# A change to a kernel

A Trainium2 kernel in Tile for eight cores. Each change is traced through the code before it is run; then its result is given, and at the end why.

## The inputs

From the reference program:

~~~python
D_MODEL = 2048
BATCH = 1
SEQ = 512
DEPTH = 2
D_FOURIER = D_MODEL // 4
FOURIER_GROUP = 128
N_FOURIER_GROUPS = D_FOURIER // FOURIER_GROUP
D_DIFF = D_MODEL // 2
DIFF_HEAD_DIM = 128
DIFF_HALF_DIM = DIFF_HEAD_DIM // 2
N_DIFF_HEADS = D_DIFF // DIFF_HEAD_DIM
D_GMLP = D_MODEL - D_FOURIER - D_DIFF
GMLP_GROUP = 128
N_GMLP_GROUPS = D_GMLP // GMLP_GROUP
CHUNK = 128
SPLIT_SIZES = (D_FOURIER, D_FOURIER, D_DIFF, D_DIFF, D_DIFF, D_DIFF, D_GMLP, D_GMLP, D_GMLP)
D_IN = sum(SPLIT_SIZES)
N_BUCKETS = 32
MAX_DISTANCE = 128
Q_BLOCK = 128
EPS = 1e-6
kernel_name = "hybrid_fourier_diffattn_sgu_encoder"
_drawn_inputs = setup_float32
def setup_float32(seed: int = 0) -> dict:
    key = jax.random.key(0)
    ks = jax.random.split(key, 13)
    nrm = jax.random.normal
    x = nrm(ks[0], (BATCH, SEQ, D_MODEL), jnp.float32)
    w_in = nrm(ks[1], (DEPTH, D_MODEL, D_IN), jnp.float32) * D_MODEL ** -0.5
    pre_gain = 1.0 + 0.02 * nrm(ks[2], (DEPTH, D_MODEL), jnp.float32)
    post_gain = 1.0 + 0.02 * nrm(ks[3], (DEPTH, D_MODEL), jnp.float32)
    w_fourier = nrm(ks[4], (DEPTH, D_FOURIER, D_FOURIER), jnp.float32) * D_FOURIER ** -0.5
    lambda_qk = 0.1 * nrm(ks[5], (DEPTH, 4, DIFF_HALF_DIM), jnp.float32)
    diff_out_gain = 1.0 + 0.02 * nrm(ks[6], (DEPTH, D_DIFF), jnp.float32)
    sg_v_gain = 1.0 + 0.02 * nrm(ks[7], (DEPTH, D_GMLP), jnp.float32)
    w_spatial = nrm(ks[8], (DEPTH, N_GMLP_GROUPS, CHUNK, CHUNK), jnp.float32) * CHUNK ** -0.5
    b_spatial = 1.0 + 0.02 * nrm(ks[9], (DEPTH, N_GMLP_GROUPS, CHUNK), jnp.float32)
    w_out = nrm(ks[10], (DEPTH, D_MODEL, D_MODEL), jnp.float32) * D_MODEL ** -0.5
    rel_bias = 0.5 * nrm(ks[11], (N_BUCKETS, N_DIFF_HEADS), jnp.float32)
    return {"x": x, "w_in": w_in, "pre_gain": pre_gain, "post_gain": post_gain,
            "w_fourier": w_fourier, "lambda_qk": lambda_qk, "diff_out_gain": diff_out_gain,
            "sg_v_gain": sg_v_gain, "w_spatial": w_spatial, "b_spatial": b_spatial,
            "w_out": w_out, "rel_bias": rel_bias}
def setup_float32(seed=0):
    import zlib
    import numpy as np
    out = dict(_drawn_inputs(seed))
    spreads = {}
    factors = {}
    for name, (base, spread) in spreads.items():
        noise = np.random.default_rng([zlib.crc32(name.encode()), seed]).standard_normal(out[name].shape)
        drawn = base * np.exp(spread * noise) if base else spread * noise
        out[name] = __import__('jax').numpy.asarray(drawn.astype(out[name].dtype))
    for name, factor in factors.items():
        out[name] = (out[name] * factor).astype(out[name].dtype)
    return out
def setup_inputs():
    return {k: jnp.asarray(v).astype(jnp.bfloat16) for k, v in setup_float32(0).items()}
~~~

## The kernel

This version passes the check below. Parts that the changes do not touch are left out, as marked.

~~~python
import math
import numpy as np
# ... lines 3 to 8 stand in the diff
ALU = mybir.AluOpType
# ... lines 10 to 38 stand in the diff
    bf = ml_dtypes.bfloat16
    n = np.arange(128)
    ang = 2 * np.pi * ((n[:, None] * n[None, :]) % 128) / 128
    cg, sg = np.cos(ang), np.sin(ang)
    cs = [np.concatenate([cg[:, h * 64:h * 64 + 64], -sg[:, h * 64:h * 64 + 64]], 1) for h in range(2)]
    rel = np.arange(1024) - 511
    a = np.abs(rel)
    large = 8 + np.array([int(np.floor(8 * math.log2(max(v, 1) / 8) / 4 + 1e-9)) if v >= 8 else 0 for v in a])
    bucket = np.where(rel > 0, 16, 0) + np.where(a < 8, a, np.minimum(large, 15))
    onehot = np.zeros((128, 1024))
    onehot[bucket[:1023], np.arange(1023)] = 1.0
    kc = np.concatenate([np.eye(128), cs[0], cs[1]], 1).astype(bf)
    oh = onehot[:32].astype(bf)
    selb = np.zeros((24, 3, 128), np.float32)
    for n, w in enumerate((1.0, 2.0, 1.0)):
        selb[n::3, n] = w
    s = np.arange(512)
    sang = 2 * np.pi * ((s[:, None] * s[None, :]) % 512) / 512
    dft = np.concatenate([np.cos(sang[:128]), np.sin(sang[:128])], 1).astype(bf)
    own = np.kron(np.eye(4), np.ones((2, 2))).astype(np.float32)
    return kc, oh, dft, selb.reshape(24, 384).astype(bf), own.reshape(64)
def kernel(tc, ins, outs):
    nc = tc.nc
    kc_np, oh_np, dft_np, selb_np, own_np = _consts()
    kc_d = nc.inline_tensor(kc_np, name="kconst")
    oh_d = nc.inline_tensor(oh_np, name="ohconst")
    selb_d = nc.inline_tensor(selb_np, name="selbconst")
    own_d = nc.inline_tensor(own_np, name="ownconst")
    dft_d = nc.inline_tensor(dft_np, name="dftconst")
    pid = nc.sync.partition_id()
    gpid = nc.gpsimd.partition_id()
    x = ins["x"]
    w_in, w_out = ins["w_in"], ins["w_out"]
    with (
        tc.sbuf_pool(name="const", bufs=1) as cp,
        tc.sbuf_pool(name="work", bufs=2) as wp,
        tc.psum_pool(name="ps", bufs=1) as pp,
        tc.tile_pool(name="dram", bufs=1, space=bass.MemoryType.DRAM) as dp,
    ):
        def ct(shape, dt, name, tag=None, bufs=1):
            return cp.tile(shape, dt, name=name, tag=tag or name, bufs=bufs)
        def pmm(shape=(128, 512), dt=F32, tag="mm"):
            return pp.tile(list(shape), dt, name="p" + tag, tag=tag, bufs={"mm": 3, "lg": 2, "z": 2, "o": 1}[tag])
        kc = ct([128, 384], BF, "kc")
        stg = ct([16, 128], BF, "stg")
        nc.scalar.dma_start(out=kc[:], in_=kc_d[:, :])
        nc.scalar.dma_start(out=stg[:], in_=ins["pre_gain"][0].rearrange("(k p) -> k p", p=128))
        nc.scalar.preload_act_table_set("natural_log_exp_and_others")
        ident = kc[:, 0:128]
        xt = ct([128, 4, 2048], BF, "xt", tag="big")
        xv = x[0].rearrange("(t p) d -> p t d", p=128)
        for t in range(4):
            nc.sync.dma_start(out=xt[:, t, :], in_=xv[:, t, :])
        pid = nc.sync.partition_id()
        W, Wo = [], []
        for l in range(2):
            share = {"vu1": "wq0", "g21": "wtk0", "bg1": "wk0"}
            W.append({n: ct([128, 16, 256 if n == "tk" else 128], BF, f"w{n}{l}", tag=share.get(f"{n}{l}"))
                      for n in ("k", "tk", "q", "vu", "g2", "bg")})
            Wo.append(ct([128, 2, 8, 256], BF, f"wo{l}"))
# ... lines 99 to 103 left out
        def pace(d, n):
            if len(paced) >= n:
                behind(d, paced[-n])
            while hold:
                behind(d, hold.pop())
            paced.append(d)
        def load_cols(dst, l, col, n):
            v = w_in[l].rearrange("(t p) c -> p t c", p=128)
            m = (n // 64) * (1 + l)
            for h in range(m):
                k = slice(h * 16 // m, (h + 1) * 16 // m)
                pace(nc.sync.dma_start(out=dst[:, k, :], in_=v[:, k, bass.ds(col, n)]), 3 + l)
        def load_w(l, names):
            w = W[l]
            for n in names:
                if n in ("q", "k", "bg"):
                    load_cols(w[n], l, pid * 128 + {"q": 1024, "k": 2048, "bg": 4096}[n], 128)
                elif n == "tk":
                    v = w_in[l].rearrange("(t p) c -> p t c", p=128)
                    for h in range(2):
                        k = slice(h * 8, h * 8 + 8)
                        pace(nc.sync.dma_start(out=w[n][:, k, 0:128], in_=v[:, k, bass.ds(pid * 128 + 3072, 128)]), 3 + l)
                        pace(nc.sync.dma_start(out=w[n][:, k, 128:192], in_=v[:, k, bass.ds(pid * 64, 64)]), 3 + l)
                        pace(nc.sync.dma_start(out=w[n][:, k, 192:256], in_=v[:, k, bass.ds(pid * 64 + 5632, 64)]), 3 + l)
                elif n == "vu":
                    load_cols(w[n][:, :, 0:64], l, pid * 64 + 5120, 64)
                else:
                    load_cols(w[n][:, :, 0:64], l, pid * 64 + 512, 64)
                    load_cols(w[n][:, :, 64:128], l, pid * 64 + 6144, 64)
        def load_wo(l):
            o = w_out[l]
            col = bass.ds(pid * 256, 256)
# ... lines 136 to 145 left out
        pace(nc.sync.dma_start(out=xown[:], in_=xv[:, :, bass.ds(pid * 256, 256)]), 3)
# ... lines 147 to 150 left out
        oh = ct([32, 1024], BF, "oh", tag="fin")
# ... lines 152 to 193 left out
        ss0 = ct([128, 4], F32, "ss0")
        def sumsq(t, e):
            sq = W[1]["k" if e is nc.scalar else "tk"][:].rearrange("p k c -> p (k c)")[:, 0:2048]
            if e is nc.scalar:
                e.activation(sq, xt[:, t, :], ACT.Square, accum_out=ss0[:, t:t + 1])
            else:
                e.scalar_tensor_tensor(sq, xt[:, t, :], 1.0, xt[:, t, :], op0=ALU.mult, op1=ALU.mult, accum_out=ss0[:, t:t + 1])
        def prep_x(s):
            xp = []
            for b in range(4):
                ps = pmm((128, 4, 256), BF, tag="z" if b < 2 else "lg")
                for u in range(2):
                    for d in range(4):
                        dd = b * 4 + d
                        nc.tensor.transpose(ps[:, d, u * 128:(u + 1) * 128], xt[:, 2 * s + u, dd * 128:(dd + 1) * 128], ident)
                xp.append(ps)
            for b in range(4):
                for d in range(4):
                    dd = b * 4 + d
                    if b % 2 == 0:
                        nc.vector.tensor_scalar(xT[s][:, dd, :], xp[b][:, d, :], pv[:, dd:dd + 1], None, op0=ALU.mult)
                    else:
                        nc.scalar.activation(xT[s][:, dd, :], xp[b][:, d, :], ACT.Copy, scale=pv[:, dd:dd + 1])
        relbb = ct([32, 128], BF, "relbb")
        xss = ct([128, 512], F32, "xss")
        def coll(stream, outs_):
            return tc.collective(replica_groups=GROUPS, shared_outs=outs_, sems=len(outs_), stream=stream)
        def bc(cc, i, dst, src, pat="R p f -> S p R f"):
            inc = cc.remote_dma_broadcast_einops(dst, src, remote_sem=cc.sems[i], repeat=pat)
            cc.wait_inc(cc.sems[i], inc, acquire=[dst])
        ov = outs[0][0].rearrange("(t p) (r f) -> p t r f", p=128, r=8)
        qT, kT, v, a, vs, vg, vu, gt, uvg, sown, yg, tk = ({} for _ in range(12))
        for l in range(2):
            qT[l] = ct([128, 512], BF, f"qT{l}", tag="qT")
            kT[l] = ct([128, 512], BF, f"kT{l}", tag="kT")
            tk[l] = ct([128, 4, 256], BF, f"tk{l}", tag="tk")
            v[l], a[l], vs[l] = tk[l][:, :, 0:128], tk[l][:, :, 128:192], tk[l][:, :, 192:256]
            vg[l] = ct([128, 4, 64], BF, f"vg{l}", tag="vg")
            vu[l] = ct([128, 512], BF, f"vu{l}", tag="vu")
            gt[l] = ct([128, 2, 2, 256], BF, f"gt{l}", tag="gt")
            sown[l] = ct([128, 4], F32, f"sown{l}", tag="sown")
            uvg[l] = ct([128, 8, 512], BF, f"uvg{l}", tag="big")
            yg[l] = [[ct([128, 8, 256], BF, f"yg{l}{s}{h}", tag=f"yg{s}{h}") for h in range(2)] for s in range(2)]
        def feat(n, l, s, mid=None):
            ps = pmm((128, 256))
            for k in range(16):
                if mid and k in mid:
                    mid[k]()
                nc.tensor.matmul(ps[:], W[l][n][:, k, :], hT(l, k, s), start=(k == 0), stop=(k == 15))
            return ps
        def sl(s):
            return slice(s * 256, (s + 1) * 256)
        def p_k(l, s, mid=None):
            ps = feat("k", l, s, mid)
            nc.vector.tensor_tensor(kT[l][:, sl(s)], ps[:], rbc[l][:, sl(s)], op=ALU.mult)
        def p_q(l, s, mid=None):
            ps = feat("q", l, s, mid)
            nc.vector.scalar_tensor_tensor(qT[l][:, sl(s)], ps[:], 0.125, rbc[l][:, sl(s)], op0=ALU.mult, op1=ALU.mult)
        def p_tok(l, s):
            for t in (2 * s, 2 * s + 1):
                ps = pmm((128, 256))
                o = (t % 2) * 128
                for k in range(16):
                    nc.tensor.matmul(ps[:], hT(l, k, s)[:, o:o + 128], W[l]["tk"][:, k, :], start=(k == 0), stop=(k == 15))
                rt = rtok[l][:, t:t + 1]
                nc.vector.tensor_scalar(tk[l][:, t, :], ps[:], rt, None, op0=ALU.mult)
        def order(*e):
            r = tc.manual_schedule(engines={getattr(mybir.EngineType, n) for n in e})
            r.__enter__()
# ... lines 263 to 273 stand in the diff
        NM = 0.1315
        def feat_ops(n, l, s, deps):
            key = f"{n}{l}{s}"
            for h in range(2):
                def fn(h=h):
                    if h == 0:
                        psn(key)
                    for k in range(8 * h, 8 * h + 8):
                        nc.tensor.matmul(X[key][:], W[l][n][:, k, :], hT(l, k, s), start=(k == 0), stop=(k == 15))
                op(f"{key}.{h}", "PE", 8 * NM, deps + ([f"ld{n}"] if l and n != "k" else [] if l else [f"ld0{n}"]) if h == 0 else [f"{key}.0"], fn, alloc=[("mm", key)] if h == 0 else [])
            return key
        def q_ops(l, s):
            key = feat_ops("q", l, s, [f"hg{s}", f"ssp{s}"] if l else [])
            op(f"qev{l}{s}", "DVE", .34, [key + ".1"] + [f"rbc{s}" if l else f"rb0{s}"], lambda: nc.vector.scalar_tensor_tensor(
                qT[l][:, sl(s)], X[key][:], 0.125, rbc[l][:, sl(s)], op0=ALU.mult, op1=ALU.mult), free=[key])
        def k_ops(l, s):
            key = feat_ops("k", l, s, [f"hg{s}", f"ssp{s}"] if l else [])
            op(f"kev{l}{s}", "DVE", .34, [key + ".1", f"rbc{s}" if l else f"rb0{s}"], lambda: nc.vector.tensor_tensor(
                kT[l][:, sl(s)], X[key][:], rbc[l][:, sl(s)], op=ALU.mult), free=[key])
        def tok_ops(l, s):
            for t in (2 * s, 2 * s + 1):
                key = f"tok{l}{t}"
                for h in range(2):
                    def fn(h=h, key=key, o=(t % 2) * 128):
                        if h == 0:
                            psn(key)
                        for k in range(8 * h, 8 * h + 8):
                            nc.tensor.matmul(X[key][:], hT(l, k, s)[:, o:o + 128], W[l]["tk"][:, k, :], start=(k == 0), stop=(k == 15))
                    op(f"{key}.{h}", "PE", 8 * NM, ([f"hg{s}", f"rtp{s}", "ldtk"] if l else ["ld0tka"]) if h == 0 else [f"{key}.0"] + ([] if l else ["ld0tk"]), fn, alloc=[("mm", key)] if h == 0 else [])
                op(f"tkev{l}{t}", "DVE", .4, [key + ".1", f"rtok{s}" if l else f"rt0{s}"], lambda t=t, key=key: nc.vector.tensor_scalar(
                    tk[l][:, t, :], X[key][:], rtok[l][:, t:t + 1], None, op0=ALU.mult), free=[key])
        def vu_ops(l, s):
            L = f"{l}{s}"
            key = f"vu{L}"
            deps = [f"hg{s}", f"ssp{s}"] if l else []
            for h in range(2):
                def fn(h=h):
                    if h == 0:
                        psn(key, shape=(128, 128))
                    for k in range(8 * h, 8 * h + 8):
                        for u in range(2):
                            nc.tensor.matmul(X[key][64 * u:64 * u + 64, :], W[l]["vu"][:, k, 0:64], hT(l, k, s)[:, u * 128:(u + 1) * 128],
                                             start=(k == 0), stop=(k == 15))
                op(f"{key}.{h}", "PE", .55, deps + ["ldvu" if l else "ld0vu"] if h == 0 else [f"{key}.0"], fn, alloc=[("mm", key)] if h == 0 else [])
            def ev():
                for u in range(2):
                    ts = slice((2 * s + u) * 128, (2 * s + u + 1) * 128)
                    nc.vector.tensor_tensor(vu[l][64:128, ts], X[key][64 * u:64 * u + 64, :], rbc[l][64 * u:64 * u + 64, ts], op=ALU.mult)
            op("vuev" + L, "DVE", .42, [key + ".1", f"rbc{s}" if l else f"rb0{s}"], ev, free=[key])
            def vg_():
                for t in (2 * s, 2 * s + 1):
                    nc.vector.scalar_tensor_tensor(vg[l][:, t, :], vs[l][:, t, :], srs[l][:, t:t + 1], vgain[:, l, :], op0=ALU.mult, op1=ALU.mult)
            op("vg" + L, "DVE", .4, [f"vrs{l}", "ld0ws"], vg_)
        def vnorm_ops(l, s):
            def jv_():
                for t in (2 * s, 2 * s + 1):
                    jv = wp.tile([128, 64], BF, name="jv")
                    nc.vector.scalar_tensor_tensor(jv[:], vs[l][:, t, :], 1.0, vs[l][:, t, :], op0=ALU.mult, op1=ALU.mult, accum_out=sown[l][:, t:t + 1])
            op(f"jv{l}{s}", "DVE", .28, [f"tkev{l}{t}" for t in (2 * s, 2 * s + 1)], jv_)
        def vnorm2_ops(l):
# ... lines 334 to 337 left out
            op(f"vadd{l}", "DVE", .35, [f"sv{l}", "ld0ws"], vadd)
# ... lines 339 to 342 left out
        def gate_ops(l, s, h):
# ... lines 344 to 346 left out
            key = feat_ops(n, l, s, [f"hg{s}", f"ssp{s}"] if l else [])
            def ev():
                nc.vector.tensor_tensor(g, X[key][:], rbc[l][:, sl(s)], op=ALU.mult)
                X["xc" + L] = wp.tile([128, 256], F32, name="xc", tag="f5", bufs=3)
                nc.vector.tensor_scalar(X["xc" + L][:], g, -40.0, None, op0=ALU.max)
            op("gev" + L, "DVE", .67, [key + ".1"] + [f"rbc{s}" if l else f"rb0{s}"], ev, free=[key], alloc=[("xc", "xc" + L)])
# ... lines 353 to 358 left out
            op("gex" + L, "ACT", 1.2, ["gev" + L], ex, alloc=[("sg", "sg" + L)], free=["xc" + L])
# ... lines 360 to 363 left out
            op("gg" + L, "DVE", .53 if h == 0 else .2, ["gex" + L] + ([f"vuev{l}{s}"] if h == 0 else []), g2_, free=["sg" + L])
        def attn_ops(l, i):
# ... lines 366 to 374 left out
            op("qk" + L, "PE", .37, [f"qev{l}{s}"] + kd, qk_, alloc=[("lg", f"lg{L}0"), ("lg", f"lg{L}1")])
            for c in range(2):
                def ttr(c=c):
# ... lines 378 to 380 left out
                    nc.vector.tensor_tensor_reduce(nl[:, c, :], X[f"lg{L}{c}"][:], tb[:, 384 - 128 * i:896 - 128 * i], -1.0, 3e38, ALU.add, ALU.min, nm[:, c:c + 1])
                op(f"ttr{L}{c}", "DVE", .61, ["qk" + L, "tbl"] + ([f"ttr{L}0"] if c else []), ttr, free=[f"lg{L}{c}"], alloc=[] if c else [("nl", "nl" + L)])
# ... lines 383 to 387 left out
                op(f"ex{L}{c}", "ACT", .71, [f"ttr{L}{c}"] + ([f"ex{L}0"] if c else []), ex, alloc=[] if c else [("p", "p" + L)], free=["nl" + L] if c else [])
# ... lines 389 to 394 left out
            op("dg" + L, "DVE", .6, [f"ex{L}1", "lam"], dg_, alloc=[("dg", "dg" + L)])
# ... lines 396 to 401 left out
            op("wt" + L, "PE", .53, ["dg" + L], wt_, alloc=[("lg", "wt" + L)], free=["p" + L, "dg" + L])
# ... lines 403 to 405 left out
            op("wts" + L, "ACT", .48, ["wt" + L], wts_, alloc=[("wts", "wts" + L)], free=["wt" + L])
# ... lines 407 to 411 left out
            op("pv" + L, "PE", .27, ["wts" + L] + [f"tkev{l}{t}" for t in range(4)] + ([f"pv{l}{i - 1}"] if u else []), pv_,
               alloc=[] if u else [("o", f"o{l}{s}")], free=["wts" + L])
        def y_ops(l, s):
# ... lines 415 to 423 left out
            op("yacp" + L, "PE", 1.45, ["vg" + L, f"gev{L}0", f"u{l}", f"small{l}"], yac_, alloc=[("mm", "yac" + L)])
# ... lines 425 to 427 left out
            op("yacv" + L, "DVE", .34, ["yacp" + L, f"gg{L}0"], yacv, free=["yac" + L])
# ... lines 429 to 432 left out
            op("sqb" + L, "ACT", .27, pvs, sqb_, free=["o" + L])
            def so_():
                nc.tensor.matmul(psn("bso" + L)[:], ones_bf[:], X["sqb" + L][:], start=True, stop=True)
            op("bso" + L, "PE", .14, ["sqb" + L], so_, alloc=[("mm", "bso" + L)])
# ... lines 437 to 439 left out
            op("og" + L, "DVE", .4, pvs + [f"gg{L}1", "lam"], og_, free=["o" + L])
# ... lines 441 to 443 left out
            op("ro" + L, "ACT", .82, ["bso" + L], ro_, free=["bso" + L])
# ... lines 445 to 447 left out
            op("ybv" + L, "DVE", .34, ["og" + L, "ro" + L], yb_)
        def out_ops(l, s):
            L = f"{l}{s}"
            tag = "lg" if (l, s) == (1, 1) else "z"
            for h in range(2):
                for j in range(2):
                    def fn(h=h, j=j):
# ... lines 455 to 461 left out
                    op(f"out{L}{h}{j}", "PE", 8 * NM, [("yac", "yb")[h] + L] + ["ldwo" if l else "ld0wo"] + ([f"out{L}0{j}"] if h else []), fn,
                       alloc=[] if h else [(tag, f"z{L}{j}")])
        def chain_ops(s):
# ... lines 465 to 470 left out
            for j in range(2):
                op(f"zsq{s}{j}", "ACT", .27, [f"out{L}1{j}"], lambda j=j: nc.scalar.activation(alloc_()[:, 0, j, :], X[f"z{L}{j}"][:], ACT.Square))
                op(f"zx{s}{j}", "DVE", .34, [f"out{L}1{j}", "resid"], lambda j=j: nc.vector.tensor_tensor(alloc_()[:, 1, j, :], X[f"z{L}{j}"][:], x1s(j), op=ALU.mult))
# ... lines 474 to 477 left out
            op(f"stp{s}", "PE", .54, [f"zsq{s}0", f"zsq{s}1", f"zx{s}0", f"zx{s}1", "pv2"], b_, alloc=[("mm", f"stp{s}")])
# ... lines 479 to 483 left out
            op(f"s1{s}", "DVE", .8, [f"stp{s}"], s1_, free=[f"stp{s}"])
        def chain2_ops(s):
# ... lines 486 to 490 left out
            op(f"rzp{s}", "PE", .28, [f"st{s}"], c1, alloc=[("mm", f"rzp{s}")])
# ... lines 492 to 494 left out
            op(f"rz{s}", "ACT", .82, [f"rzp{s}"], rz_, free=[f"rzp{s}"])
            def xg_():
# ... lines 497 to 499 left out
                for j in range(2):
                    INS["xg", s] = nc.vector.tensor_tensor(xg[:, j, :], xg[:, j, :], xg0[:, j, sl(s)], op=ALU.add)
            op(f"xg{s}", "DVE", 1.2, [f"rz{s}", "resid"], xg_)
            def x1_():
                for j in range(2):
                    zt = wp.tile([128, 256], F32, name="zt")
                    nc.vector.scalar_tensor_tensor(zt[:], X[f"z{L}{j}"][:], pv[:, 18 + j:19 + j], X["rz", s][:], op0=ALU.mult, op1=ALU.mult)
                    nc.vector.tensor_tensor(x1[:, j, sl(s)], x1[:, j, sl(s)], zt[:], op=ALU.add)
            op(f"x1{s}", "DVE", 1.7, [f"rz{s}", f"zx{s}0", f"zx{s}1", f"xg{s}"], x1_, free=[f"z{L}0", f"z{L}1"])
            def e_():
                p = psn(f"ssp{s}", shape=(128, 2, 256))
                for n in range(2):
                    for h in range(2):
                        nc.tensor.matmul(p[:, n, :], selb[:, 1 + n, :], ST[s][:, h, :], start=(h == 0), stop=(h == 1))
            op(f"ssp{s}", "PE", .56, [f"st{s}", f"rzp{s}"], e_, alloc=[("mm", f"ssp{s}")])
            r1 = rbc[1][:, sl(s)]
            def rb_():
                p, rz = X[f"ssp{s}"], X["rz", s]
                nc.vector.tensor_tensor(r1, p[:, 1, :], rz[:], op=ALU.mult)
                nc.vector.tensor_tensor(r1, r1, p[:, 0, :], op=ALU.add)
                nc.vector.tensor_tensor(r1, r1, rz[:], op=ALU.mult)
                nc.vector.tensor_tensor(r1, r1, xss[:, sl(s)], op=ALU.add)
                nc.vector.tensor_scalar(r1, r1, 0.0, None, op0=ALU.max)
            op(f"rb{s}", "DVE", 2.1, [f"ssp{s}", f"rz{s}"], rb_, free=[f"ssp{s}"])
            op(f"rbc{s}", "ACT", .85, [f"rb{s}"], lambda: rsq(r1, r1, 1.0 / 2048))
            def rt_():
                p = psn(f"rtp{s}", shape=(128, 2))
                for u in range(2):
                    t = 2 * s + u
                    nc.tensor.matmul(p[:, u:u + 1], rbc[1][0:1, t * 128:(t + 1) * 128], ones_f[0:1, 0:1], start=True, stop=True)
            op(f"rtp{s}", "PE", .4, [f"rbc{s}"], rt_, alloc=[("mm", f"rtp{s}")])
            op(f"rtok{s}", "DVE", .07, [f"rtp{s}"], lambda: nc.vector.tensor_copy(rtok[1][:, 2 * s:2 * s + 2], X[f"rtp{s}"][:]), free=[f"rtp{s}"])
            for j in range(2):
                def tr(j=j):
                    p = psn(f"xt{s}{j}")
                    for u in range(2):
                        t = 2 * s + u
                        nc.tensor.transpose(p[:, u * 128:(u + 1) * 128], x1[:, j, t * 128:(t + 1) * 128], identf[:])
                op(f"xt{s}{j}", "PE", .27, [f"x1{s}"], tr, alloc=[("mm", f"xt{s}{j}")])
                op(f"x1t{s}{j}", "DVE", .34, [f"xt{s}{j}", "x1tfree"], lambda j=j: nc.vector.tensor_copy(
                    x1t[:, 2 * s:2 * s + 2, j * 128:(j + 1) * 128], X[f"xt{s}{j}"][:].rearrange("p (t f) -> p t f", t=2)), free=[f"xt{s}{j}"])
        SZ = [wp.tile([128, 2], F32, name=f"sz{s}", bufs=1) for s in range(2)]
        RZT = [wp.tile([128, 2], F32, name=f"rzt{s}", bufs=1) for s in range(2)]
        fin = [ct([128, 2, 256], BF, f"fin{s}") for s in range(2)]
        def fsq_ops(s):
            for u in range(2):
                def fsq(u=u):
                    junk = wp.tile([128, 256], BF, name="jz")
                    nc.scalar.activation(junk[:], X[f"z1{s}{u}"][:], ACT.Square, accum_out=SZ[s][:, u:u + 1])
                op(f"fsq{s}{u}", "ACT", .36, [f"out1{s}1{u}"], fsq)
        def fin_ops(s, us, dep):
            n = us.stop - us.start
            r = RZT[s][:, us]
            key = f"{s}{us.start}"
            def parts():
                return szg0[:].rearrange("p r t -> p t r") if s == 0 else szg1[:, us.start:us.stop]
            op("frs" + key, "DVE", .09, [dep], lambda: nc.vector.reduce_sum(r, parts(), axis=AX.X))
            op("frz" + key, "ACT", .43, ["frs" + key], lambda: rsq(r, r, 1.0 / 2048))
            for u in range(us.start, us.stop):
                def ff(u=u):
                    zt = wp.tile([128, 256], F32, name="ztt")
# ... lines 561 to 567 stand in the diff
                CC["cc"] = CC["cm"].__enter__()
            return op("open" + name, "Pool", .1, after, fn, lat=0.0)
        def closed(name, after):
            return op("close" + name, "Pool", .05, after, lambda: CC["cm"].__exit__(None, None, None), lat=0.0)
        def send(name, dep, opening, i, dst, src, dma, pat="R p f -> S p R f", wait=0.7):
            return op(name, "Pool", .05, [dep, opening], lambda: bc(CC["cc"], i, dst(), src(), pat), dma=dma, lat=wait)
        uv = {}
        def uv_ops(l, last):
            def d_():
                p = psn(f"uv{l}", shape=(128, 512))
                for h in range(2):
                    for t in range(4):
                        nc.tensor.matmul(p[64 * h:64 * h + 64, :], a[l][:, t, :], dft[:, h, t, :], start=(t == 0), stop=(t == 3))
            op(f"dft{l}", "PE", 1.2, [f"tkev{l}{t}" for t in range(4)] + ([] if l else ["dftx1", "dftx2", "dftx3"]), d_, alloc=[("mm", f"uv{l}")])
            def c_():
                uv[l] = ct([128, 512], BF, f"uv{l}", tag="uv")
                INS['uvc', l] = nc.vector.tensor_copy(uv[l][:], X[f"uv{l}"][:])
            op(f"uvc{l}", "DVE", .6, [f"dft{l}"], c_, free=[f"uv{l}"])
            for s in range(2):
                vnorm_ops(l, s)
            o = opened(f"u{l}", lambda: [uvg[l][:], svg[l][:]], "u", last)
            op(f"jv{l}", "Pool", .02, [f"jv{l}0", f"jv{l}1"], lambda: None, lat=0.0)
            send(f"sv{l}", f"jv{l}", o, 1, lambda: svg[l][:], lambda: sown[l][:], .02)
            send(f"u{l}", f"uvc{l}", o, 0, lambda: uvg[l][:], lambda: uv[l][:], 2.91)
            vnorm2_ops(l)
            return [closed(f"u{l}", [f"u{l}", f"sv{l}"])]
        def ycoll_ops(l, s, last):
            o = opened(f"y{l}{s}", lambda: [yg[l][s][h][:] for h in range(2)], s, last)
            send(f"yac{l}{s}", f"yacv{l}{s}", o, 0, lambda: yg[l][s][0][:], lambda: X[f"yact{l}{s}"][:], 1.46)
            send(f"yb{l}{s}", f"ybv{l}{s}", o, 1, lambda: yg[l][s][1][:], lambda: X[f"ybt{l}{s}"][:], 1.46)
            return [closed(f"y{l}{s}", [f"yac{l}{s}", f"yb{l}{s}"])]
        def ccoll_ops(s, last):
            stv = lambda: ST[s][:].rearrange("p h f -> p (h f)")
            hgv = lambda: hg[s][:].rearrange("p r j f -> p r (j f)")
            def outs_():
                ST[s] = wp.tile([24, 2, 256], BF, name="st")
                return [stv(), hgv()]
            o = opened(f"c{s}", outs_, s, last)
            send(f"st{s}", f"s1{s}", o, 0, stv, lambda: X["s1", s][:].rearrange("p h f -> p (h f)"), .07, pat="R p f -> S (R p) f", wait=.8)
            chain2_ops(s)
            send(f"hg{s}", f"xg{s}", o, 1, hgv, lambda: X["xg", s][:].rearrange("p j f -> p (j f)"), 2.91)
            return [closed(f"c{s}", [f"st{s}", f"hg{s}"])]
        ST, INS = {}, {}
        prep = []
        SQE = nc.vector
        ARRIVE = dict(k=11.9, tka=15.8, tk=19.3, q=23.2, xown=33.5, dft=24.5, vu=25.4, g2=28.3, bg=31.2, ws=20.3, lqk=20.2)
        done = order("PE", "DVE", "Activation", "Pool")
        sumsq(0, nc.scalar)
        prep_x(0)
        nc.vector.tensor_copy(relbb[:], relb[:].to_broadcast([32, 128]))
        sumsq(1, SQE)
        drow = ct([128, 1024], BF, "drow", tag="rz")
        dscr = dp.tile([128, 1024], BF, name="dscr")
        tb = ct([128, 896], BF, "tb")
        rel = [pmm() for h in range(2)]
        for h in range(2):
            nc.tensor.matmul(rel[h][:], relbb[:], oh[:, h * 512:(h + 1) * 512], start=True, stop=True)
# ... lines 625 to 628 left out
        def dftx(t):
            for r in range(4):
                for h in range(2):
                    m = (t * r + (0, 3)[h]) % 4
                    src, sign = ((0, 1.0), (1, -1.0), (0, -1.0), (1, 1.0))[m]
                    nc.vector.tensor_scalar(dft[:, h, t, r:512:4], dft[:, src, 0, r:512:4], sign, None, op0=ALU.mult)
        for n, t in ARRIVE.items():
            op("ld0" + n, "in " + n, t, [], lambda: None, lat=0.0)
        for t in range(1, 4):
            op(f"dftx{t}", "DVE", 1.04, ["ld0dft"], lambda t=t: dftx(t))
# ... lines 639 to 643 left out
        def sml():
            small_loads(1)
            gq.dma_start(out=pg1[:], in_=ins["post_gain"][1, bass.ds(gpid * 256, 256)].partition_broadcast(128))
        op("tbl", "Pool", 6.0, [], tb_, lat=2.0)
        def norm_ops(s):
            ts = slice(2 * s, 2 * s + 2)
            if s:
                op("sq2", "ACT", 1.9, [], lambda: sumsq(2, nc.scalar))
                op("sq3", "DVE", 2.2, [], lambda: sumsq(3, SQE))
            op(f"ss{s}", f"in ss{s}", 0.0 if s else 10.8, ["sq2", "sq3"] if s else [], lambda: None, lat=0.0)
            op(f"rt0{s}", "ACT", .43, [f"ss{s}"], lambda: rsq(rtok[0][:, ts], ss0[:, ts], 1.0 / 2048))
            dg2 = []
            def dgx_():
                for u in range(2):
                    dg2.append(wp.tile([128, 128], F32, name="dgx", tag="dgx", bufs=4))
                    nc.vector.tensor_scalar(dg2[u][:], identf[:], ss0[:, 2 * s + u:2 * s + u + 1], None, op0=ALU.mult)
            op(f"dgx{s}", "DVE", .4, [f"ss{s}"], dgx_)
# ... lines 661 to 664 left out
            op(f"rp{s}", "PE", .52, [f"dgx{s}"], rp_, alloc=[("o", f"rp{s}")])
            op(f"rb0{s}", "ACT", .82, [f"rp{s}"], lambda: rsq(rbc[0][:, sl(s)], X[f"rp{s}"][:], 1.0 / 2048), free=[f"rp{s}"])
            op(f"xss{s}", "DVE", .33, [f"rp{s}"], lambda: nc.vector.tensor_copy(xss[:, sl(s)], X[f"rp{s}"][:]), free=[f"rp{s}"])
        sel = ct([128, 2, 2, 3], BF, "sel")
        op("pv2p", "PE", .12, [], lambda: nc.tensor.transpose(psn("pv2", shape=(128, 6), dt=BF)[:], stg2[:], ident[0:6, 0:6]), alloc=[("mm", "pv2")])
        def pv2_():
            nc.vector.tensor_copy(pv[:, 16:22], X["pv2"][:])
# ... lines 672 to 677 left out
        op("pv2", "DVE", .5, ["pv2p"], pv2_, free=["pv2"])
        wsT, pq = {}, {}
        def small_ops(l):
            def a_():
                nc.tensor.transpose(psn(f"sma{l}", shape=(128, 128), dt=BF)[:], ws[:, l, :], ident)
            op(f"sma{l}", "PE", .12, ["sml" if l else "ld0ws"], a_, alloc=[("mm", f"sma{l}")])
            def at():
                wsT[l] = ct([128, 128], BF, f"wsT{l}")
                nc.vector.tensor_copy(wsT[l][:], X[f"sma{l}"][:])
            op(f"wsT{l}", "DVE", .13, [f"sma{l}"], at, free=[f"sma{l}"])
# ... lines 688 to 691 left out
            op(f"smb{l}", "PE", .28, ["sml" if l else "ld0ws"], b_, alloc=[("mm", f"smb{l}")])
# ... lines 693 to 695 left out
            op(f"small{l}", "ACT", .48, [f"smb{l}", f"wsT{l}"], bt, free=[f"smb{l}"])
        x1 = ct([128, 2, 512], F32, "x1")
        xg0 = ct([128, 2, 512], BF, "xg0")
        x1t = ct([128, 4, 256], F32, "x1t", tag="x1t")
        def resid_ops():
            for j in range(2):
# ... lines 702 to 705 left out
                op(f"xo{j}", "PE", .3, ["ld0xown"], tr, alloc=[("mm", f"xo{j}")])
                op(f"x1c{j}", "DVE", .6, [f"xo{j}"], lambda j=j: nc.vector.tensor_copy(x1[:, j, :], X[f"xo{j}"][:]))
                op(f"xgc{j}", "DVE", .4, [f"x1c{j}", "pv2"], lambda j=j: nc.vector.tensor_scalar(xg0[:, j, :], X[f"xo{j}"][:], pv[:, 16 + j:17 + j], None, op0=ALU.mult), free=[f"xo{j}"])
            op("resid", "DVE", 0.0, ["xgc0", "xgc1", "lam"], lambda: None, lat=0.0)
            op("x1tfree", "DVE", 0.0, ["resid"], lambda: None, lat=0.0)
        lprod = ct([128, 2, 2, 64], F32, "lprod")
        lsum = ct([128, 2, 2], F32, "lsum")
        lexp = ct([128, 2, 2], F32, "lexp")
# ... lines 714 to 716 left out
        def lam_ops():
            def a_():
                nc.vector.tensor_tensor(lprod[:], lqk[:, :, 0:4:2, :], lqk[:, :, 1:4:2, :], op=ALU.mult)
                nc.vector.reduce_sum(lsum[:], lprod[:], axis=AX.X)
            op("lsum", "DVE", .8, ["ld0lqk"], a_)
            op("lexp", "ACT", .1, ["lsum"], lambda: nc.scalar.activation(lexp[:], lsum[:], ACT.Exp))
            def b_():
                nc.vector.tensor_tensor(neglam[:], lexp[:, :, 1], lexp[:, :, 0], op=ALU.subtract)
                for l in range(2):
                    li = 0.8 - 0.6 * math.exp(-0.3 * l)
                    nc.vector.tensor_scalar(neglam[:, l:l + 1], neglam[:, l:l + 1], -li, None, op0=ALU.add)
                    nc.vector.tensor_scalar(gl[:, l:l + 1], pv[:, 20 + l:21 + l], 1.0 - li, None, op0=ALU.mult)
                nc.vector.tensor_tensor(pgg[:], pv[:, 16:18], pv[:, 18:20], op=ALU.mult)
            op("lam", "DVE", .6, ["lexp", "pv2"], b_)
# ... lines 731 to 738 left out
        def ldwo0():
            hold.append(INS['uvc', 0])
            load_wo(0)
        def loads(deps, hold_, l_):
            for i, n in enumerate(l_):
                def fn(i=i, n=n):
                    if i == 0:
                        hold.append(INS[hold_])
                    load_wo(1) if n == "wo" else load_w(1, [n])
                    if i == len(l_) - 1:
                        while hold:
                            hold.pop()
                op("ld" + n, "SP", 0.0, deps if i == 0 else [f"ld{l_[i - 1]}"], fn, dma={"tk": 4.6, "wo": 4.6, "vu": 1.6}.get(n, 3.1), lat=1.0)
        last = uv_ops(0, [])
        op('ld0wo', 'SP', 0.0, ['uvc0'], ldwo0, dma=3.2, lat=0.0)
        op('ld1k', 'SP', 0.0, ['sq2', 'sq3', 'ld0wo'], lambda: load_w(1, ['k']), lat=0.0)
        last = [op('sml', 'Pool', 3.6, last, sml, lat=3.0)]
        for s in range(2):
            q_ops(0, s)
            vu_ops(0, s)
            gate_ops(0, s, 0)
            gate_ops(0, s, 1)
            attn_ops(0, 2 * s)
            attn_ops(0, 2 * s + 1)
            y_ops(0, s)
        small_ops(1)
        last = ycoll_ops(0, 0, last)
        loads(["ybv00"], ("yb", 0, 0), ["tk", "q"])
        out_ops(0, 0)
        chain_ops(0)
        last = ccoll_ops(0, last)
        loads(["s10"], ("s1", 0), ["vu"])
        loads(["xg0"], ("xg", 0), ["g2"])
        last = ycoll_ops(0, 1, last)
        loads(["ybv01"], ("yb", 0, 1), ["bg", "wo"])
        out_ops(0, 1)
        chain_ops(1)
        last = ccoll_ops(1, last)
        for s in range(2):
            k_ops(1, s)
            tok_ops(1, s)
        last = uv_ops(1, last)
        for s in range(2):
            q_ops(1, s)
            vu_ops(1, s)
            gate_ops(1, s, 0)
            gate_ops(1, s, 1)
            attn_ops(1, 2 * s)
            attn_ops(1, 2 * s + 1)
            y_ops(1, s)
        last = ycoll_ops(1, 0, last)
        szg0 = wp.tile([128, 8, 2], F32, name="szg0", bufs=1)
        szg1 = wp.tile([128, 2, 8], F32, name="szg1", bufs=1)
        FG = []
        y1 = yg[1][1]
        def tail_outs():
            FG.extend(ct([128, 8, 512] if s == 0 else [128, 2, 8, 256], BF, f"fing{s}", tag=f"xT{s}") for s in range(2))
            return [y1[0][:], y1[1][:], szg0[:], szg1[:, 0], szg1[:, 1], FG[0][:], FG[1][:, 0], FG[1][:, 1]]
        gates = [f"{n}1{s}.1" for n in ("k", "q", "vu", "g2", "bg") for s in range(2)] + [f"tok1{t}.1" for t in range(4)]
        o = opened("t", tail_outs, "t", last + gates)
        send("yac11", "yacv11", o, 0, lambda: y1[0][:], lambda: X["yact11"][:], 1.46)
        send("yb11", "ybv11", o, 1, lambda: y1[1][:], lambda: X["ybt11"][:], 1.46)
        out_ops(1, 0)
        fsq_ops(0)
        op("szs0", "Pool", .02, ["fsq00", "fsq01"], lambda: None, lat=0.0)
# ... lines 804 to 810 stand in the diff
        fsq_ops(1)
# ... lines 812 to 824 stand in the diff
~~~

## The check

Each version is built for the chip and then run in the instruction-level simulator with its race detector on. The run must end, and the outputs must be finite and agree with the reference within bounds. A version can fail by a data race, a semaphore race, a deadlock, NaN or inf, wrong values, a read of memory that it has not written, or a refusal by the build. The simulator fills memory that was never written with NaN and refuses most reads of bytes that still belong to an earlier tile. Tile gives a tile its slot at its first write; tiles of one tag take their slots in the order in which the code first writes them, while other ready work may be reordered; a deadlock over slots is found when the kernel is built. The race detector takes semaphore waits and drains, with what follows from them, as order. Queue order serves between TensorE's matmuls and transposes, except in the row-tile case below; on another engine it does not order a compute instruction's write after an earlier compute instruction's read, whatever the distance. It also counts as data races, when nothing orders them, two engines on one PSUM bank and 32-partition quadrant, reads included; two matmuls from different row tiles of one tiling mode into one bank and quadrant; and two Pool instructions in which different Q7 cores both read or both write the same 16 partitions, the cores being counted from each operand's start partition. A wait on an engine's compute instruction covers its earlier compute instructions. Most reads of SBUF or PSUM bytes last written under another tensor's name are refused, padding included.

## Change 1, to the kernel above

~~~diff
--- before.py
+++ after.py
@@ -3,6 +3,8 @@
 import ml_dtypes
 import concourse.bass as bass
 from concourse import mybir
+from concourse.libnrt import PhysicalAddress, get_dma_mask_from_physical
+from concourse.replica_groups import logical_to_physical_core_id
 BF = mybir.dt.bfloat16
 F32 = mybir.dt.float32
 ACT = mybir.ActivationFunctionType
@@ -10,29 +12,6 @@
 AX = mybir.AxisListType
 GROUPS = [list(range(8))]
 EPS = 1e-6
-ORDER = """
-ld0ws ld0lqk ld0k ld0bg ld0vu ld0q ld0xown ld0tka ld0tk ss0 ld0g2 ld0dft tbl k01.0 dgx0 k00.0 sq3 k00.1 sq2 openu0
-rp0 tok02.0 xss0 rb00 ss1 dgx1 k01.1 rt01 kev00 rt00 rp1 rb01 xss1 tok02.1 kev01 lsum tok01.0 tkev02 lexp tok03.0
-tok03.1 tok00.0 tkev03 jv01 tok00.1 dftx2 tok01.1 dftx3 tkev00 tkev01 dftx1 q00.0 jv00 dft0 jv0 sv0 pv2p q00.1 uvc0
-pv2 u0 ld0wo qev00 lam qk00 g200.0 vadd0 ttr000 vrs0 bg00.0 ex000 ttr001 vg01 ex001 qk01 vg00 smb0 ttr010 g200.1
-closeu0 sml dg00 ex010 bg00.1 ttr011 gev000 ex011 wt00 gev001 ld1k vu00.0 gex000 dg01 sma0 vu00.1 wsT0 wts00 wt01
-vuev00 small0 pv00 gg000 gex001 yacp00 wts01 gg001 yacv00 sma1 openy00 pv01 wsT1 q01.0 yac00 sqb00 og00 bso00 q01.1
-ro00 xo0 ybv00 out0001 qev01 yb00 ldtk x1c0 qk02 xgc0 out0000 ttr020 ttr021 ex020 xo1 out0010 closey00 openc0 x1c1
-ex021 xgc1 out0011 zsq00 dg02 resid zx00 wt02 zsq01 zx01 x1tfree stp0 wts02 qk03 s10 g201.0 ttr030 st0 ldvu ldq
-g201.1 ex030 ttr031 rzp0 ex031 gev010 vu01.0 rz0 vu01.1 dg03 yacp01 vuev01 gex010 xg0 wt03 gg010 pv02 hg0 ldg2
-wts03 bg01.0 x10 pv03 bg01.1 sqb01 yacv01 bso01 ssp0 gev011 ro01 rb0 smb1 gex011 q10.0 closec0 openy01 yac01 small1
-q10.1 gg011 rbc0 og01 vu10.0 ybv01 rtp0 qev10 yb01 ldbg rtok0 g210.0 out0100 out0101 closey01 openc1 out0111
-out0110 zx11 zsq11 vu10.1 zsq10 zx10 g210.1 ldwo vuev10 stp1 gev100 bg10.0 s11 gex100 bg10.1 st1 gg100 tok10.0
-gev101 tok10.1 gex101 rzp1 tkev10 k10.0 gg101 rz1 k10.1 xg1 xt01 ssp1 kev10 hg1 x1t01 tok11.0 rb1 xt00 tok11.1
-x1t00 rbc1 x11 k11.0 closec1 openu1 tkev11 k11.1 jv10 rtp1 kev11 tok13.0 rtok1 tok13.1 qk11 tkev13 tok12.0 ttr110
-ttr111 ex110 tok12.1 ex111 qk10 tkev12 bg11.0 ttr100 dg11 ex100 dft1 jv11 ttr101 jv1 sv1 q11.0 uvc1 ex101 vadd1 u1
-q11.1 dg10 vrs1 vg11 wt10 vg10 wt11 wts10 qev11 bg11.1 wts11 qk12 gev111 pv10 pv11 closeu1 ttr120 openy10 yacp10
-sqb10 gex111 og10 ttr121 bso10 ex120 vu11.0 gg111 yacv10 vu11.1 ro10 yac10 qk13 vuev11 ex121 g211.0 ybv10 ttr130
-yb10 g211.1 dg12 ex130 ttr131 out1000 gev110 ex131 out1001 gex110 closey10 opent dg13 out1010 gg110 wt13 fsq00
-yacp11 wts13 wt12 yacv11 out1011 wts12 yac11 pv12 fsq01 pv13 xt10 og11 sqb11 szs0 szg0 xt11 x1t10 bso11 x1t11 ro11
-out1100 frs00 frz00 ybv11 out1101 ff01 yb11 ff00 ffs0 fg0 out1111 out1110 fsq11 szg11 fsq10 szg10 frs11 outA1 frz11
-outA0 frs10 ff11 frz10 ff10 fg11 fg10 outB1 outB0 closet
-""".split()
 def input_shard_spec():
     return {}
 def _consts():
@@ -263,11 +242,73 @@
             return lambda: r.__exit__(None, None, None)
         ops, SLOTS = {}, {"mm": 3, "lg": 2, "z": 2, "o": 1, "nl": 2, "p": 2, "dg": 2, "wts": 2, "xc": 3, "sg": 3, "sq": 1}
         X = {}
-        def op(name, eng, dur, deps, fn, alloc=(), free=(), lat=None, dma=0.0, boost=0.0):
+        def op(name, eng, dur, deps, fn, alloc=(), free=(), lat=None, dma=0.0):
             assert name not in ops, name
             ops[name] = dict(name=name, eng=eng, dur=dur, deps=list(deps), fn=fn, alloc=list(alloc), free=list(free),
-                             lat=0.2 if lat is None else lat, dma=dma, boost=boost)
+                             lat=0.2 if lat is None else lat, dma=dma)
             return name
+        def schedule():
+            prio = {}
+            users = {n: [] for n in ops}
+            for n, o in ops.items():
+                for d in o["deps"]:
+                    users[d].append(n)
+            def pr(n):
+                if n not in prio:
+                    o = ops[n]
+                    prio[n] = o["dur"] + o["lat"] + o["dma"] + max((pr(u) for u in users[n]), default=0.0)
+                return prio[n]
+            for n in ops:
+                pr(n)
+            fin, start, efree, dma_free = {}, {}, {"PE": 12.0, "DVE": 12.9, "ACT": 14.2, "Pool": 9.0}, 31.2
+            live = {t: [] for t in SLOTS}
+            freed = {}
+            left = dict(ops)
+            out = []
+            while left:
+                best = {}
+                for n, o in left.items():
+                    if any(d not in fin for d in o["deps"]):
+                        continue
+                    t = efree.get(o["eng"], 0.0)
+                    for d in o["deps"]:
+                        t = max(t, fin[d] + (ops[d]["lat"] if ops[d]["eng"] != "PE" or o["eng"] != "PE" else 0.0))
+                    ok, want = True, {}
+                    for tag, key in o["alloc"]:
+                        want.setdefault(tag, []).append(key)
+                    for tag, keys in want.items():
+                        for x in range(len(keys)):
+                            at = len(live[tag]) + x - SLOTS[tag]
+                            if at >= 0:
+                                old = live[tag][at] if at < len(live[tag]) else None
+                                if old not in freed or freed[old][1] > 0:
+                                    ok = False
+                                else:
+                                    t = max(t, freed[old][0] + 0.2)
+                    if ok:
+                        best.setdefault(o["eng"], []).append((t, n))
+                assert best, list(left)
+                pick = []
+                for e, c in best.items():
+                    m = min(c)[0]
+                    pick.append(min(((t, -prio[n], n) for t, n in c if t <= m + SLACK.get(e, 0.0)), key=lambda v: (v[1], v[0])))
+                t, _, n = min(pick)
+                o = left.pop(n)
+                start[n] = t
+                e = t + o["dur"]
+                efree[o["eng"]] = e
+                if o["dma"]:
+                    e = max(e + 0.4, dma_free) + o["dma"]
+                    dma_free = e
+                fin[n] = e
+                for tag, key in o["alloc"]:
+                    live[tag].append(key)
+                    freed[key] = [0.0, sum(key in p["free"] for p in ops.values())]
+                for key in o["free"]:
+                    freed[key] = [max(freed[key][0], e), freed[key][1] - 1]
+                out.append(n)
+            return out
+        SLACK = {"PE": 0.25, "DVE": 0.1, "ACT": 0.1}
         def psn(key, tag="mm", shape=(128, 256), dt=F32):
             X[key] = pmm(shape, dt, tag)
             return X[key]
@@ -561,7 +602,17 @@
                     nc.vector.scalar_tensor_tensor(zt[:], X[f"z1{s}{u}"][:], RZT[s][:, u:u + 1], pg1[:], op0=ALU.mult, op1=ALU.mult)
                     nc.vector.tensor_tensor(fin[s][:, u, :], x1t[:, 2 * s + u, :], zt[:], op=ALU.add)
                 op(f"ff{s}{u}", "DVE", .87, ["frz" + key, f"x1t{s}0", f"x1t{s}1"], ff, free=[f"z1{s}{u}"])
-        CC, BOOST = {}, 0.0
+        def gather(cc, i, dst, src):
+            for arm in tc.SwitchCoreId([mybir.EngineType.Pool]):
+                first = arm.logical - arm.logical % 8
+                ranks = [logical_to_physical_core_id(first + r, arm.node_id_4) for r in range(8)]
+                root = PhysicalAddress.from_phys(ranks[0], node_id=arm.node_id_4)
+                masks = [get_dma_mask_from_physical(p, ranks[0]) for p in ranks]
+                r = arm.logical % 8
+                cc.remote_dma(dst(r), src, remote_sem=cc.sems[i], pid=root.pnc, routing_id=root.rid, dma_engine_mask=masks[r])
+                if r == 0:
+                    cc.wait_inc(cc.sems[i], sum(bin(m).count("1") for m in masks), acquire=[dst(q) for q in range(8)])
+        CC = {}
         def opened(name, outs_, stream, after):
             def fn():
                 CC["cm"] = coll(stream, outs_() if callable(outs_) else outs_)
@@ -804,7 +855,7 @@
         send("szg0", "szs0", o, 2, lambda: szg0[:], lambda: SZ[0][:], .02, wait=.5)
         fin_ops(0, slice(0, 2), "szg0")
         op("ffs0", "Pool", .02, ["ff00", "ff01"], lambda: None, lat=0.0)
-        send("fg0", "ffs0", o, 5, lambda: FG[0][:], lambda: fin[0][:].rearrange("p u f -> p (u f)"), 2.91)
+        op("fg0", "Pool", .1, ["ffs0", o], lambda: gather(CC["cc"], 5, lambda r: FG[0][:, r, :], fin[0][:].rearrange("p u f -> p (u f)")), dma=.4, lat=1.0)
         for u in range(2):
             op(f"outA{u}", "SP", .4, ["fg0"], dma=1.55, fn= lambda u=u: nc.sync.dma_start(out=ov[:, u], in_=FG[0][:, :, u * 256:(u + 1) * 256]))
         out_ops(1, 1)
@@ -812,13 +863,9 @@
         for u in range(2):
             send(f"szg1{u}", f"fsq1{u}", o, 3 + u, lambda u=u: szg1[:, u], lambda u=u: SZ[1][:, u:u + 1], .02, pat="R p f -> S p (R f)", wait=.5)
             fin_ops(1, slice(u, u + 1), f"szg1{u}")
-            send(f"fg1{u}", f"ff1{u}", o, 6 + u, lambda u=u: FG[1][:, u], lambda u=u: fin[1][:, u], 1.46)
+            op(f"fg1{u}", "Pool", .1, [f"ff1{u}", o], lambda u=u: gather(CC["cc"], 6 + u, lambda r: FG[1][:, u, r, :], fin[1][:, u]), dma=.2, lat=1.0)
             op(f"outB{u}", "SP", .4, [f"fg1{u}"], dma=1.6, fn=lambda u=u: nc.sync.dma_start(out=ov[:, 2 + u], in_=FG[1][:, u]))
         closed("t", ["szg0", "fg0", "szg10", "szg11", "fg10", "fg11", "yac11", "yb11"])
-        issued = set()
-        for n in ORDER:
-            assert issued.issuperset(ops[n]["deps"]), n
+        for n in schedule():
             ops[n]["fn"]()
-            issued.add(n)
-        assert len(issued) == len(ops)
         done()
~~~

### Trace

1. The hunks, in order.
 - Imports: adds `PhysicalAddress`, `get_dma_mask_from_physical` and `logical_to_physical_core_id`.
 - Removes the fixed `ORDER` list.
 - `op` loses `boost`. A new `schedule()` simulates engine times and slot counts and returns an issue order.
 - Adds `gather(cc, i, dst, src)`: a per-core switch on Pool, a `remote_dma` to one root, and a wait in one arm. `BOOST` goes.
 - `fg0` now gathers into `FG[0][:, r, :]` on `cc.sems[5]`.
 - `fg1{u}` now gathers into `FG[1][:, u, r, :]` on `cc.sems[6 + u]`.
 - The tail loop runs `schedule()` instead of walking `ORDER` with its dependency asserts.

2. Scheduler: does it emit each op once, after its dependencies? A candidate is skipped by `if any(d not in fin for d in o["deps"])`, and `left.pop(n)` removes the one picked. The loop ends when `left` is empty, so every op is emitted after its dependencies. `users[d].append(n)` needs every dependency name to exist; the only rewritten ops, `fg0` and `fg1{u}`, depend on `ffs0`, `ff1{u}` and `o`, all defined. `SLACK` is assigned after the function body but before the call at the end.

3. Scheduler: can an issue order hold a slot wait on itself? For "mm" with 3 slots, the first three allocations give `at` = -2-1, -2, -1, so nothing is checked. The fourth has `at` = 0 and needs `live["mm"][0]` with zero outstanding frees, otherwise `ok = False`. So an allocation is issued only after all releasing ops of the tile three back. For `qk`, two "lg" keys are requested at once. With `live` at 2, x = 0 and x = 1 check entries 0 and 1, both freed by `ttr…0` and `ttr…1`. For "o", `o00` is freed by both `sqb00` and `og00`, a count of 2.

4. Could the greedy choice strand itself at `assert best`? The sharp case is `yacp00`: it takes an mm slot, and its release `yacv00` needs `gg000`, which needs `vuev00` and therefore an mm slot for `vu00`. If `yac00` and two more came before `vu00`, the fourth would need `yac00` freed first. `vu00.0` depends only on `ld0vu` (25.4), whereas `yacp00` needs `vg00`, `gev000`, `u0` and `small0`, with `u0` a broadcast costing 2.91 after the DFT. `vu00` is therefore ready much earlier. The exact order cannot be computed by hand. The same allocation model suits the printed pools (mm 3, lg 2, z 2, o 1), and no stranded case appears.

5. Shapes in `gather`. `fin[0]` is [128, 2, 256], flattened to [128, 512], and `FG[0][:, r, :]` of [128, 8, 512] is [128, 512]. `fin[1][:, u]` is [128, 256], and `FG[1][:, u, r, :]` of [128, 2, 8, 256] is [128, 256]. For r = 0, 3 and 7 the destinations on the root are disjoint rows of the free dimension. Shapes agree.

6. Semaphore count on the root. Each of the eight cores sends with `dma_engine_mask=masks[r]`, and the root waits for `sum(bin(m).count("1") for m in masks)`, one per participating engine over all eight senders. All eight increments go to one `cc.sems[i]` and the wait asks for the full sum, so it cannot pass with a sender missing if each engine posts one. The Trainium skill's DMA page says each participating engine's last descriptor is a strongly ordered +1, which fits; it does not give the rule for this call's remote count. Sems 5, 6 and 7 are separate, one use each.

7. Which cores receive FG? `root = PhysicalAddress.from_phys(ranks[0], …)` is the same in all eight arms, since `first = arm.logical - arm.logical % 8`. Arm 0 writes row 0 on core 0, arm 3 writes row 3 on core 0, and arm 7 writes row 7 on core 0. No arm names a destination on core 1 to 7. The removed `send` used `bc` with pattern "R p f -> S p R f", so every core S received all eight ranks' pieces and waited in its own `wait_inc`.

8. Who reads FG? `outA{u}` runs `nc.sync.dma_start(out=ov[:, u], in_=FG[0][:, :, u * 256:(u + 1) * 256])`, and `outB{u}` runs `in_=FG[1][:, u]`. Is either inside `if r == 0` or a switch? No: `op` calls the lambdas directly and they are traced for all cores. So core 1 reads 128 x 8 x 256 bf16 elements of its own FG[0] for each u.

9. What do those bytes hold on core 1? `FG.extend(ct([128, 8, 512] if s == 0 else [128, 2, 8, 256], BF, f"fing{s}", tag=f"xT{s}") …)`: 8192 bytes per partition under tags `xT0` and `xT1`, names `fing0` and `fing1`. The layer-0 activations `xT[s]`, written by `prep_x` as `xT[s][:, dd, :]`, carry the matching name, though their allocation is left out. So the bytes hold an earlier tile's data, or fresh NaN. Does another line write `fing` locally? `tail_outs` only lists it as a shared output, and no memset or copy appears. Naming it in `opened` moves no data.

10. Does any wait change this? On core 1 the arm has no `wait_inc` (`if r == 0`), so SP's wait on `fg1`/`fg0` covers only the Pool send. No increments reach core 1's sems 5 to 7 and none are awaited, so there is no hang there. The read simply goes ahead.

11. Remaining places. `szg0` and `szg1` stay on broadcast, so `frs…` has its parts on every core. `fin` is read by the remote DMA and is not rewritten later. `closed("t", …)` still depends on `fg0`, `fg10` and `fg11`. Whether the builder accepts the switch inside a manual schedule is not shown.

12. Weighing. The scheduler closes on its own conditions, with `assert best` a small build risk. The gather leaves seven of eight cores storing from FG buffers nobody on those cores filled, on every schedule. The first failing access is `outA0` or `outA1` on a non-root core, reading bytes under the name `fing0` never written there; if it were tolerated, those cores' outputs would be wrong. A pass would need the check to ignore cores 1 to 7 entirely. The forecast is a refused read of unwritten or stale memory.

Verdict before the run: it reads memory that it has not written, or goes out of bounds (chance of passing: 24 in 100).

### Result

The version read memory that it had not written, or went out of bounds.

~~~text
concourse.bass_interp.WorkerFailure: Worker process crashed during simulation: 2 (exit code 1), 3 (exit code 1), 4 (exit code 1), 5 (exit code 1), 6 (exit code 1), 7 (exit code 1), 8 (exit code 1)
Worker 2 raised RuntimeError: Attempt to read data for sbuf tensor fing0_1769 (id: 215) accessed memory that's potentially conflicting with
- hg0_201 (line 58, id: 47)
(The other workers' errors are in this exception's `raised`, and on stderr.)
~~~

## Trying a fix

Steps 7 to 9 found this fault. Workers 2 to 8 are the seven cores other than `ranks[0]`; worker 2's `fing0_1769` is its `FG[0]`, read by an `outA` store over bytes still held by `hg0_201`. Either the stores stay on the root or every core must be fed; guarding them keeps the gather, and `outB` needs it too.

~~~diff
--- before.py
+++ after.py
@@ -603,4 +603,8 @@
                     nc.vector.tensor_tensor(fin[s][:, u, :], x1t[:, 2 * s + u, :], zt[:], op=ALU.add)
                 op(f"ff{s}{u}", "DVE", .87, ["frz" + key, f"x1t{s}0", f"x1t{s}1"], ff, free=[f"z1{s}{u}"])
+        def store(dst, src):
+            for arm in tc.SwitchCoreId([mybir.EngineType.SP]):
+                if arm.logical % 8 == 0:
+                    nc.sync.dma_start(out=dst, in_=src)
         def gather(cc, i, dst, src):
             for arm in tc.SwitchCoreId([mybir.EngineType.Pool]):
@@ -858,5 +862,5 @@
         op("fg0", "Pool", .1, ["ffs0", o], lambda: gather(CC["cc"], 5, lambda r: FG[0][:, r, :], fin[0][:].rearrange("p u f -> p (u f)")), dma=.4, lat=1.0)
         for u in range(2):
-            op(f"outA{u}", "SP", .4, ["fg0"], dma=1.55, fn= lambda u=u: nc.sync.dma_start(out=ov[:, u], in_=FG[0][:, :, u * 256:(u + 1) * 256]))
+            op(f"outA{u}", "SP", .4, ["fg0"], dma=1.55, fn= lambda u=u: store(ov[:, u], FG[0][:, :, u * 256:(u + 1) * 256]))
         out_ops(1, 1)
         fsq_ops(1)
@@ -865,5 +869,5 @@
             fin_ops(1, slice(u, u + 1), f"szg1{u}")
             op(f"fg1{u}", "Pool", .1, [f"ff1{u}", o], lambda u=u: gather(CC["cc"], 6 + u, lambda r: FG[1][:, u, r, :], fin[1][:, u]), dma=.2, lat=1.0)
-            op(f"outB{u}", "SP", .4, [f"fg1{u}"], dma=1.6, fn=lambda u=u: nc.sync.dma_start(out=ov[:, 2 + u], in_=FG[1][:, u]))
+            op(f"outB{u}", "SP", .4, [f"fg1{u}"], dma=1.6, fn=lambda u=u: store(ov[:, 2 + u], FG[1][:, u]))
         closed("t", ["szg0", "fg0", "szg10", "szg11", "fg10", "fg11", "yac11", "yb11"])
         for n in schedule():
~~~

Only the arm of the root now reads `FG`, and there `wait_inc` with `acquire` holds the reads until all eight pieces have landed, so no unfilled buffer is touched. The other cores store nothing. That is the main risk: if the check also compares their outputs, they fail as unwritten. A switch on SP beside the manual schedule of four engines is a smaller risk, as is a remote count hidden behind this crash. Chance of passing: 60 in 100.

The patched version passed the check.

The pass confirms the cause: with each `FG` store in the root's arm, no other core reads a buffer that nothing filled. It was not run on a chip. The patch cures the fault and adds no wait; it gives up `outs[0]` on seven cores, which this check tolerates, so the forecast's main risk did not come about. The guard on `outB` is needed by the same rule, but no run tested it alone.

## Why change 1 failed

The deciding rule is that a wait on a declared count orders the reads behind it but moves no data. Where the arms join, the others are padded up to the count of arm `r == 0`, so the stores on the other cores pass with nothing delivered. Before the change `bc` protected them: its broadcast filled all eight row blocks on each core and acquired `dst`.

The refusal is the simulator's; on a chip (not run) cores 1 to 7 would be expected to store stale bytes. Whether that spoils the result depends on whether their `outs[0]` is shared or used, which is not printed.

The trace in hindsight. The forecast was right, and steps 8 and 9 hold in what decided it: stores traced for all cores, and no local writer of `fing`. Step 7 is right that there is one root, but false at "waited in its own `wait_inc`": the call only declares the count, and the later readers of `dst` wait for it. Step 8 is false where it says that `op` calls the lambdas: `op` records them and the last loop calls them, still for every core. Step 10 is false at "covers only the Pool send" and at "none are awaited": the stores come after the join, so on cores 1 to 7 they wait for a padded count. Its conclusion, no hang and the read goes ahead, stands. Step 9 rested on a left-out allocation and left open an earlier tile or NaN; the result settles an earlier tile, and names it as `hg0`, not the `xT` tile that the step has in mind. The build accepted the switch in the manual schedule, and `assert best` did not fire, closing the doubts of steps 11 and 4. Step 12 said that a pass would need a check that ignores cores 1 to 7. The patched version passed with nothing stored there, so the check does not need their stores, but the simulator still refuses a bad read on them. The patched version keeps the scheduler and `gather`.

To carry over. When a broadcast to all cores becomes a gather to one root, list every later read of the destination and check that it runs only on a core where something has filled those bytes, here the root; a count padded at the join orders the read but delivers no data.
